# A change to a kernel

A Trainium2 kernel in raw Bass. Each change is traced through the code before it is run; then its result is given, and at the end why.

## The inputs

From the reference program:

~~~python
D_MODEL = 2048
BATCH = 1
SEQ = 256
DEPTH = 2
CHUNK = 64
N_MIXERS = 3
NORM_EPS = 1e-6
NEG = -1e30
D_FF = -(-8 * D_MODEL // (3 * 256)) * 256
CONV_WIDTH = 31
MLA_HEADS = D_MODEL // 128
Q_LORA_RANK = 512
KV_LORA_RANK = 512
QK_NOPE_DIM = 128
QK_ROPE_DIM = 64
V_HEAD_DIM = 128
MLA_ROPE_THETA = 10000.0
Q_BLOCK = 128
SWA_HEAD_DIM = 64
SWA_HEADS = D_MODEL // SWA_HEAD_DIM
SWA_KV_HEADS = SWA_HEADS // 8
WINDOW = 128
WINDOW_CHUNKS = WINDOW // CHUNK
SWA_ROPE_THETA = 150000.0
N_CONV_LAYERS = len(range(0, DEPTH, N_MIXERS))
N_MLA_LAYERS = len(range(1, DEPTH, N_MIXERS))
N_SWA_LAYERS = len(range(2, DEPTH, N_MIXERS))
kernel_name = 'hybrid_chunk_causal_conv_mla_swa_encoder'
~~~

The reference program's inputs, by name, type and shape:

~~~text
x: float32 [1, 256, 2048]
positions: int32 [1, 256]
attn_norm_g: float32 [2, 2048]
ffn_norm_g: float32 [2, 2048]
final_norm_g: float32 [2048]
conv_w_pw1: float32 [1, 2048, 4096]
conv_b_pw1: float32 [1, 4096]
conv_w_dw: float32 [1, 31, 2048]
conv_b_dw: float32 [1, 2048]
conv_ln_g: float32 [1, 2048]
conv_ln_b: float32 [1, 2048]
conv_w_pw2: float32 [1, 2048, 2048]
conv_b_pw2: float32 [1, 2048]
mla_w_dq: float32 [1, 2048, 512]
mla_q_norm_g: float32 [1, 512]
mla_w_uq: float32 [1, 512, 3072]
mla_w_dkv: float32 [1, 2048, 576]
mla_kv_norm_g: float32 [1, 512]
mla_w_ukv: float32 [1, 512, 4096]
mla_w_o: float32 [1, 2048, 2048]
swa_w_qkv: float32 [0, 2048, 2560]
swa_b_qkv: float32 [0, 2560]
swa_sinks: float32 [0, 32]
swa_w_o: float32 [0, 2048, 2048]
swa_b_o: float32 [0, 2048]
ffn_w_gate: float32 [2, 2048, 5632]
ffn_w_up: float32 [2, 2048, 5632]
ffn_w_down: float32 [2, 5632, 2048]
~~~

## The kernel

This version passes the check below. Parts that the changes do not touch are left out, as marked.

~~~python
from contextlib import ExitStack
import numpy as np
import concourse.bass as bass
from concourse import mybir
from concourse.alu_op_type import AluOpType as ALU
F32 = mybir.dt.float32
F32R = mybir.dt.float32r
I32 = mybir.dt.int32
ACT = mybir.ActivationFunctionType
AX = mybir.AxisListType
P = 128
D = 2048
S = 256
TT = S // P
KT = D // P
DFF = 5632
CH = 512
GK = 4
KG = KT // GK
RING = 4
LANDED = 64
EPS = 1e-6
TAPS = 31
HALO = TAPS - 1
# ... lines 25 to 34 stand in the diff
VD = 128
LORA = 512
LT = LORA // P
QH = NOPE + ROPE
KVH = NOPE + VD
# ... lines 40 to 43 left out
G_PW1 = 0
G_PW2 = G_PW1 + 2 * CC * KG
G_FFN0 = G_PW2 + CC * KG
G_DQ = G_FFN0 + 3 * FC * KG
G_DKV = G_DQ + KG
G_KR = G_DKV + KG
# ... lines 50 to 56 stand in the diff
TWO_PI = 2 * PI_DIGITS / 10 ** 59
TURN_BITS = 12
TURN_PIECES = 5
def turn_pieces():
    q = 10 ** 59 * 2 ** (TURN_BITS * TURN_PIECES) // (2 * PI_DIGITS)
    out = []
    for j in range(TURN_PIECES):
        shift = TURN_BITS * (TURN_PIECES - 1 - j)
        out.append(float(((q >> shift) & (2 ** TURN_BITS - 1)) * 2.0 ** (shift - TURN_BITS * TURN_PIECES)))
    return out
def encoder(nc, x, positions, attn_norm_g, ffn_norm_g, final_norm_g, conv_w_pw1, conv_b_pw1, conv_w_dw,
# ... lines 68 to 70 left out
    with ctx:
        def sb(name, shape, dt=F32):
            return ctx.enter_context(nc.sbuf_tensor(name, shape, dt))
        def sem(name):
            return ctx.enter_context(nc.semaphore(name))
# ... lines 76 to 89 stand in the diff
        vec_col = sb("vec_col", [P, R_ALL])
        bias1_col = sb("bias1_col", [P, 2 * KT])
        rlat = sb("rlat", [P, 2])
        rcomb = sb("rcomb", [P, 2])
        ssq = sb("ssq", [P, TT, CC])
        cosT = sb("cosT", [P, S])
        sinT = sb("sinT", [P, S])
        freq = sb("freq", [P, 1])
# ... lines 98 to 100 left out
        bn = sb("bn", [P, TT, HALVES, 6])
# ... lines 102 to 106 left out
        ps = ctx.enter_context(nc.psum_tensor("ps", [P, 8, 512], F32))
        vec_row = scratch[0:R_ALL, 1024:1024 + P]
        bias1_row = scratch[0:2 * KT, 1024 + P:1024 + 2 * P]
        tap_row = scratch[0:4 * TAPS, 1024 + 2 * P:1024 + 6 * P].rearrange("p (q c) -> p q c", q=4)
        ang, a_top, a_low, frac, turns, whole, pos_f, pos_i = [scratch[:, S * n:S * n + S] for n in range(8)]
        vbuf = scratch[:, 0:CM * (S + HALO)].rearrange("p (m s) -> p m s", m=CM)
# ... lines 113 to 128 stand in the diff
        ff_h = scratch[:, 1024:2048].rearrange("p (t f) -> p t f", t=TT)
        qT = scratch[:, 0:512].rearrange("p (a s) -> p a s", a=2)
        kT = scratch[:, 512:1024].rearrange("p (a s) -> p a s", a=2)
        v_sb = scratch[:, 1024:1536].rearrange("p (t f) -> p t f", t=TT)
# ... lines 133 to 149 left out
        def hi32(ap):
            return ap.bitcast(F32)
        x_in = [sem(f"x_in{t}") for t in range(TT)]
        warm = sem("warm")
        small_in = sem("small_in")
        bias2_in = sem("bias2_in")
# ... lines 156 to 162 stand in the diff
        vec_t = sem("vec_t")
        vec_done = sem("vec_done")
        chain = sem("chain")
        turn_ready = sem("turn_ready")
        rope_ready = sem("rope_ready")
        sq_act = sem("sq_act")
        rstd_ready = sem("rstd_ready")
# ... lines 170 to 175 stand in the diff
        glu_done = sem("glu_done")
        conv_step = sem("conv_step")
        diag_done = sem("diag_done")
        row_done = sem("row_done")
        conv_tr = sem("conv_tr")
        z_done = sem("z_done")
        z_sig_done = sem("z_sig_done")
        z_act_done = sem("z_act_done")
        out_added = sem("out_added")
# ... lines 185 to 193 left out
        pos_in = sem("pos_in")
# ... lines 195 to 209 left out
        rows_act = sem("rows_act")
        rows_dve = sem("rows_dve")
        stored = sem("stored")
# ... lines 213 to 224 stand in the diff
            return [(vec_row[R_ATTN:R_ATTN + 32, :], attn_norm_g.rearrange("l (t p) -> (l t) p", p=P)),
                    (vec_row[R_FFN:R_FFN + 32, :], ffn_norm_g.rearrange("l (t p) -> (l t) p", p=P)),
                    (vec_row[R_LNG:R_LNG + KT, :], rows(conv_ln_g[0])), (vec_row[R_LNB:R_LNB + KT, :], rows(conv_ln_b[0])),
# ... lines 228 to 230 left out
                    (freq[:, :], inv_freq)]
        block = ctx.enter_context(nc.Block())
        @block.sync
# ... lines 234 to 240 stand in the diff
            def tile_rows(w, rows, cols):
                return w.rearrange("(k p) n -> p k n", p=P)[:, rows, cols]
            x_t = x[0].rearrange("(t p) d -> p t d", p=P)
            small = small_inputs()
# ... lines 245 to 274 stand in the diff
                def up(g, c, i=None, per=0):
                    base = 0 if i is None else i * CH
                    for n, w in ((0, wg), (1, wu)):
# ... lines 278 to 280 left out
                def down(g, c, i=None, per=0):
                    base = 0 if i is None else i * CH
# ... lines 283 to 316 left out
            for t in range(TT):
                sp.wait_ge(rows_dve, t + 1)
                sp.dma_start(out_t[:, t, D // 2:], ytmp[:, t, D // 2:]).then_inc(stored, 16)
            sp.wait_ge(stored, 16 * 2 * TT)
        @block.gpsimd
        def _(pool):
            pool.memset(ident[:, :], 0.0).then_inc(consts, 1)
# ... lines 324 to 348 stand in the diff
            swap2 = swap.rearrange("p (h r) -> p h r", h=2)
            pool.tensor_scalar(swap2[:, :, 0:half], eye[:, :, half:ROPE], -1.0, None, ALU.mult).then_inc(swaps, 1)
            pool.tensor_copy(swap2[:, :, half:ROPE], eye[:, :, 0:half]).then_inc(swaps, 1)
            pool.wait_ge(swaps, 2)
            for n in range(2):
                pool.tensor_copy(twice[:, ROPE * n:ROPE * n + ROPE], ident[0:ROPE, 0:ROPE]).then_inc(swaps, 1)
# ... lines 355 to 360 left out
            for idx, (n, t) in enumerate(FINAL):
                pool.wait_ge(out_added, ADDED[5] + TT * CC * (FC - 1) + idx + 1)
                pool.tensor_tensor(ytmp[:, t, CH * n:CH * n + CH], resid[:, t, CH * n:CH * n + CH],
                                   row_bc[:, CH * n:CH * n + CH], ALU.mult).then_inc(scaled_g, 1)
        @block.scalar
        def _(act):
            small = small_inputs()
            for n in range(len(small) // 2, len(small)):
                act.dma_start(*small[n]).then_inc(small_in, 16)
            act.wait_ge(consts, 2)
            act.activation(esum[:, 0:1], ident[:, 0:1], ACT.Square).then_inc(warm, 1)
            act.wait_ge(warm, 1)
# ... lines 373 to 379 stand in the diff
                act.wait_ge(x_in[0], 16)
                act.activation(ytmp[:, 0, :], resid[:, 0, :], ACT.Square, accum_out=stat[:, 0:1]).then_inc(sq_act, 1)
# ... lines 382 to 397 stand in the diff
                    if kk % 2 == 0:
                        act.wait_ge(x_tr, XT[norm] + k // 2 + 1)
                    act.activation(x_hi[:, k, :], ps[:, TBANK[norm][n] + kk // 2, S * (kk % 2):S * (kk % 2) + S],
                                   ACT.Copy, scale=vec_col[:, gain + k:gain + k + 1]).then_inc(xhi_done, 1)
            def norm(norm, gain, done=0):
                for n in range(done, CC):
                    chunk_hi(norm, n, gain)
# ... lines 405 to 469 stand in the diff
            def square(g0):
                for j in range(3):
                    hi(g0 + 4 + j)
                with act.Fori(0, CC - 1) as i:
                    for j in range(KG):
                        hi(g0 + 7 + j, i, KG)
            act.wait_ge(xlo_done, norm_counts(1) + KT)
            act.dma_start(pos_i.bitcast(I32), positions[0:1, :].to_broadcast([P, S])).then_inc(pos_in, 16)
            square(G_PW2)
            def ffn(l, g0):
                hi(g0 + 3)
                def gate_sig(used, i=None):
                    for t in range(TT):
                        act.wait_ge(group_used, val(used, i, 12))
                        act.activation(ff_sig[:, t, :], ps[:, t, :], ACT.Sigmoid,
                                       scale=rstd[:, t:t + 1]).then_inc(ff_sig_done, 1)
# ... lines 486 to 582 left out
            for idx, (n, t) in enumerate(FINAL):
# ... lines 584 to 587 left out
                if (n, t) in TILE_END:
                    act.wait_ge(scaled_g, idx + 1)
                    act.wait_ge(rstd_ready, RSTD[6] + t)
                    act.activation(ytmp[:, t, 0:D // 2], ytmp[:, t, 0:D // 2], ACT.Copy,
                                   scale=rstd[:, t:t + 1]).then_inc(rows_act, 1)
                    act.wait_ge(rows_act, t + 1)
                    act.dma_start(out_t[:, t, 0:D // 2], ytmp[:, t, 0:D // 2]).then_inc(stored, 16)
        @block.vector
        def _(dve):
            links = [0]
            def link(ins):
                links[0] += 1
# ... lines 600 to 606 stand in the diff
                link(dve.tensor_scalar(newton[:, c].bitcast(I32), stat[:, c].bitcast(I32), 1, None, ALU.logical_shift_right))
                link(dve.tensor_scalar(root[:, c].bitcast(I32), newton[:, c].bitcast(I32), -1.0, float(0x5F3759DF),
                                       ALU.mult, ALU.add))
                for step in range(3):
                    link(dve.scalar_tensor_tensor(newton[:, c], root[:, c], -0.5, root[:, c], ALU.mult, ALU.mult))
                    link(dve.tensor_tensor(newton[:, c], newton[:, c], stat[:, c], ALU.mult))
                    last = dve.scalar_tensor_tensor(root[:, c], newton[:, c], 1.5, root[:, c], ALU.add, ALU.mult)
# ... lines 614 to 619 left out
            def chunk_lo(norm, n, gain):
                for kk in range(GK):
                    k = GK * n + kk
                    if kk % 2 == 0:
                        dve.wait_ge(xhi_done, norm_counts(norm) + k + 2)
                    dve.scalar_tensor_tensor(x_lo[:, k, :], ps[:, TBANK[norm][n] + kk // 2, S * (kk % 2):S * (kk % 2) + S],
                                             vec_col[:, gain + k:gain + k + 1], hi32(x_hi[:, k, :]),
                                             ALU.mult, ALU.subtract).then_inc(xlo_done, 1)
# ... lines 628 to 632 left out
            def first_norm(gain):
                link(dve.tensor_tensor_reduce(out=ytmp[:, 1, 0:D // 2], in0=resid[:, 1, 0:D // 2], in1=resid[:, 1, 0:D // 2],
                                              scale=1.0, scalar=0.0, op0=ALU.mult, op1=ALU.add, accum_out=stat[:, 1:2]))
# ... lines 636 to 640 left out
                for n in range(CC):
                    dve.tensor_scalar(ytmp[:, 1, CH * n:CH * n + CH], resid[:, 1, CH * n:CH * n + CH], rstd[:, 1:2],
                                      None, ALU.mult).then_inc(y_dve, 1)
                dve.wait_ge(vec_t, 1)
                dve.tensor_copy(vec_col[:, :], ps[:, 6, 0:R_ALL]).then_inc(vec_done, 1)
# ... lines 646 to 653 stand in the diff
                dve.wait_ge(out_added, ADDED[norm])
                square_sum(norm)
# ... lines 656 to 658 left out
            dve.wait_ge(y_act, CC)
            dve.wait_ge(y_dve, CC)
# ... lines 661 to 710 stand in the diff
            link(dve.tensor_scalar(stat[:, :], mv[:, :, 1], EPS, None, ALU.add))
            link(inv_sqrt())
            dve.scalar_tensor_tensor(shift[:, :], mv[:, :, 0], -1.0, rstd[:, :], ALU.mult, ALU.mult).then_inc(rstd_ready, 1)
# ... lines 714 to 738 stand in the diff
                        if i is None:
                            cols, src = slice(0, CH), ps[:, t, :]
                        else:
# ... lines 742 to 776 stand in the diff
                    cols = slice(CH * n, CH * n + CH)
                    dve.tensor_tensor(resid[:, t, cols], resid[:, t, cols], ps[:, 4 + (2 * n + t) % 4, :],
                                      ALU.add).then_inc(out_added, 1)
                    if (n, t) in TILE_END:
# ... lines 781 to 783 left out
                        inv_sqrt(c=slice(t, t + 1)).then_inc(rstd_ready, 1)
                        dve.wait_ge(rstd_ready, RSTD[6] + t)
                        dve.wait_ge(scaled_g, idx + 1)
                        dve.tensor_scalar(ytmp[:, t, D // 2:], ytmp[:, t, D // 2:], rstd[:, t:t + 1], None,
                                          ALU.mult).then_inc(rows_dve, 1)
# ... lines 789 to 953 left out
        def _(pe):
            def w_rows(tensor, slot, cols=CH):
                return tensor[:, slot, 0:(GK * CH // cols) * cols].rearrange("p (k n) -> p k n", n=cols)
            def product(dst, pairs, first, last, skip=False):
                for n, (lhsT, rhs) in enumerate(pairs):
                    ins = pe.matmul(dst, lhsT, rhs, start=first and n == 0, stop=last and n == len(pairs) - 1,
                                    skip_group_check=skip)
                return ins
# ... lines 962 to 988 left out
            def residual_transposes(norm, n, added):
                pe.wait_ge(out_added, added + TT * (n + 1))
                for b in range(2):
                    for kk in range(2):
                        for t in range(TT):
                            k = GK * n + 2 * b + kk
                            ins = pe.transpose(ps[:, TBANK[norm][n] + b, S * kk + P * t:S * kk + P * t + P],
                                               resid[:, t, P * k:P * k + P], ident[:, :])
                    ins.then_inc(x_tr, 1)
            pe.wait_ge(small_in, 16 * 10)
            pe.wait_ge(consts, 2)
            pe.transpose(ps[:, 6, 0:R_ALL], vec_row, ident[0:R_ALL, 0:R_ALL])
            pe.transpose(ps[:, 6, P:P + 2 * KT], bias1_row, ident[0:2 * KT, 0:2 * KT])
            for q in range(4):
                ins = pe.transpose(ps[:, 7, 4 * TAPS * q:4 * TAPS * q + 4 * TAPS], tap_row[:, q, :],
# ... lines 1004 to 1062 stand in the diff
                for j in range(KG):
                    if between is not None and j == KG - 1:
                        between()
                    token_group(g0 + j, None, 0, j, [ps[:, t, :] for t in range(TT)], x_hi, x_lo, GK * j, KG,
                                x_count=x_count)
                with pe.Fori(0, CC - 1) as i:
                    dst = [ps[:, bass.ds(i * TT + TT + t, 1), :].rearrange("p b n -> p (b n)") for t in range(TT)]
                    for j in range(KG):
                        token_group(g0 + KG + j, i, KG, j, dst, x_hi, x_lo, GK * j, KG)
# ... lines 1072 to 1251 left out
            KEYS = (slice(0, P), slice(P, 2 * P), slice(2 * P, 3 * P))
# ... lines 1253 to 1269 left out
XT = {0: 0, 1: KT // 2, 2: KT, 3: 3 * KT // 2, 5: 2 * KT}
TBANK = {0: (0, 2, 4, 6), 2: (0, 2, 4, 6), 3: (2, 0, 2, 4), 5: (0, 2, 4, 6)}
# ... lines 1272 to 1295 left out
~~~

## The check

Each version is built for the chip and then run in the instruction-level simulator with its race detector on. The run must end, and the outputs must be finite and agree with the reference within bounds. A version can fail by a data race, a semaphore race, a deadlock, NaN or inf, wrong values, a read of memory that it has not written, or a refusal by the build. The simulator fills memory that was never written with NaN and refuses most reads of bytes that still belong to an earlier tile. The race detector takes semaphore waits and drains, with what follows from them, as order. Queue order serves between TensorE's matmuls and transposes, except in the row-tile case below; on another engine it does not order a compute instruction's write after an earlier compute instruction's read, whatever the distance. It also counts as data races, when nothing orders them, two engines on one PSUM bank and 32-partition quadrant, reads included; two matmuls from different row tiles of one tiling mode into one bank and quadrant; and two Pool instructions in which different Q7 cores both read or both write the same 16 partitions, the cores being counted from each operand's start partition. A wait on an engine's compute instruction covers its earlier compute instructions. Most reads of SBUF or PSUM bytes last written under another tensor's name are refused, padding included.

## Change 1, to the kernel above

~~~diff
--- before.py
+++ after.py
@@ -25,10 +25,8 @@
 CC = D // CH
 CM = CH // P
 HALVES = 2 * CC
-PE_TAPS = 3
 PE_TAPS_LAST = 14
-DIAG_MORE = 2 * (PE_TAPS_LAST - PE_TAPS) - 2 * TT - (D // P - 2 * PE_TAPS)
-DVE_STEPS = 2 * (TAPS - PE_TAPS)
+DVE_STEPS = 2 * TAPS
 HEADS = 16
 NOPE = 128
 ROPE = 64
@@ -50,7 +48,6 @@
 G_ATT = G_KR + 1
 G_WO = G_ATT + 2 * PAIRS
 G_FFN1 = G_WO + CC * KG
-POOL_LO = G_FFN0 + 3
 R_ATTN, R_FFN, R_LNG, R_LNB, R_BDW, R_QN, R_KVN = 0, 32, 64, 80, 96, 112, 116
 R_ALL = 120
 PI_DIGITS = 314159265358979323846264338327950288419716939937510582097494
@@ -76,14 +73,18 @@
         resid = sb("resid", [P, TT, D])
         ytmp = sb("ytmp", [P, TT, D])
         x_hi = sb("x_hi", [P, KT, S], F32R)
+        with nc.sbuf_tensor("x_f", [P, KT, S], F32) as x_f:
+            pass
         x_lo = sb("x_lo", [P, KT, S], F32R)
         raw = sb("raw", [P, RING, GK * CH])
         w_hi = sb("w_hi", [P, RING, GK * CH], F32R)
+        with nc.sbuf_tensor("below_diag", [P, 2, GK * CH], F32):
+            with nc.sbuf_tensor("diag_last", [P, 2, PE_TAPS_LAST, P], F32) as diag_last:
+                pass
         w_lo = sb("w_lo", [P, RING, GK * CH], F32R)
         a_hi = sb("a_hi", [P, 2, LT, S], F32R)
         a_lo = sb("a_lo", [P, 2, LT, S], F32R)
         row_bc = sb("row_bc", [P, D])
-        diag_more = sb("diag_more", [P, DIAG_MORE, P])
         scratch = sb("scratch", [P, 3584])
         ident = sb("ident", [P, P])
         tap_col = sb("tap_col", [P, TAPS, KT])
@@ -113,16 +114,6 @@
         o = CM * (S + HALO)
         acc = scratch[:, o:o + CM * S].rearrange("p (m s) -> p m s", m=CM)
         glu_sig = scratch[:, o + CM * S:o + 2 * CM * S].rearrange("p (m s) -> p m s", m=CM)
-        taps = scratch[:, o + 2 * CM * S:o + 2 * CM * S + TAPS * CM].rearrange("p (w m) -> p w m", m=CM)
-        diag = row_bc[:, 0:4 * PE_TAPS * P].rearrange("p (u w c) -> p u w c", u=4, c=P)
-        slots = [diag_more[:, w, :] for w in range(DIAG_MORE)] + \
-                [ytmp[:, t, D - P * n:D - P * n + P] for t in range(TT) for n in (1, 2)] + \
-                [row_bc[:, P * w:P * w + P] for w in range(2 * PE_TAPS, D // P)]
-        early = [slots[n * (PE_TAPS_LAST - PE_TAPS):(n + 1) * (PE_TAPS_LAST - PE_TAPS)] for n in range(2)]
-        late = [[diag[:, mm, w, :] for w in range(PE_TAPS)] for mm in range(2)]
-        diag_last = [early[mm] + late[mm] for mm in range(2)]
-        order_last = [(mm, w) for mm in range(2) for w in range(PE_TAPS_LAST - PE_TAPS)] + \
-                     [(mm, w) for mm in range(2) for w in range(PE_TAPS_LAST - PE_TAPS, PE_TAPS_LAST)]
         z_buf, z_sig, z_act = [scratch[:, 1024 * n:1024 * n + 1024].rearrange("p (b f) -> p b f", b=2)
                                for n in range(3)]
         ff_sig = scratch[:, 0:1024].rearrange("p (t f) -> p t f", t=TT)
@@ -156,7 +147,6 @@
         final_g_in = sem("final_g_in")
         raw_in = [sem(f"raw_in{n}") for n in range(RING)]
         hi_done = sem("hi_done")
-        lo_pool = sem("lo_pool")
         lo_dve = sem("lo_dve")
         group_used = sem("group_used")
         consts = sem("consts")
@@ -170,6 +160,8 @@
         y_act = sem("y_act")
         y_dve = sem("y_dve")
         x_tr = sem("x_tr")
+        xf_act = sem("xf_act")
+        xf_dve = sem("xf_dve")
         xhi_done = sem("xhi_done")
         xlo_done = sem("xlo_done")
         glu_sig_done = sem("glu_sig_done")
@@ -213,12 +205,9 @@
         def val(n0, i=None, per=0):
             return n0 if i is None else i * per + n0
         def wait_lo(eng, g, i=None, per=0):
-            if g < POOL_LO:
-                eng.wait_ge(lo_pool, val(g + 1, i, per))
-            else:
-                eng.wait_ge(lo_dve, val(g - POOL_LO + 1, i, per))
+            eng.wait_ge(lo_dve, val(g - G_PW2 + 1, i, per))
         def norm_counts(n):
-            return KT * n
+            return KT * (n - 1)
         def small_inputs():
             def rows(v):
                 return v.rearrange("(t p) -> t p", p=P)
@@ -234,7 +223,9 @@
         def _(sp):
             def load(src, g, i=None, per=0, cols=CH, tiles=GK):
                 slot = g % RING
-                if g >= RING:
+                if g < G_PW2 + RING:
+                    sp.wait_ge(group_used, g - RING + 1)
+                else:
                     wait_lo(sp, g - RING, i, per)
                 sp.dma_start(raw[:, slot, 0:tiles * cols].rearrange("p (k n) -> p k n", k=tiles),
                              src).then_inc(raw_in[slot], LANDED)
@@ -245,30 +236,28 @@
             for t in range(TT):
                 sp.dma_start(resid[:, t, :], x_t[:, t, :]).then_inc(x_in[t], 16)
             w1 = conv_w_pw1[0].rearrange("(k p) (h n) -> p k h n", p=P, h=2)
-            def pw1_loads(c, i=None):
-                base = 0 if i is None else i * CH
-                for u in range(2):
+            def pw1_loads(s):
+                for j in range(KG):
+                    g = G_PW1 + KG * s + j
+                    slot = g % RING
+                    if g >= RING:
+                        sp.wait_ge(group_used, g - RING + 1)
+                    dst = raw[:, slot, :].rearrange("p (k h n) -> p k h n", k=GK, h=2)
+                    for h in range(2):
+                        if s == 0 and j == 1 and h == 0:
+                            for n in range(len(small) // 2):
+                                sp.dma_start(*small[n]).then_inc(small_in, 16)
+                            sp.wait_ge(small_in, 16 * 10)
+                        sp.dma_start(dst[:, :, h, :], w1[:, GK * j:GK * j + GK, h, CH // 2 * s:CH // 2 * (s + 1)]
+                                     ).then_inc(raw_in[slot], LANDED // 2)
+            for s in range(HALVES):
+                pw1_loads(s)
+            def square_loads(w, g0):
+                for j in range(KG):
+                    load(tile_rows(w, slice(GK * j, GK * j + GK), slice(0, CH)), g0 + j)
+                with sp.Fori(0, CC - 1) as i:
                     for j in range(KG):
-                        g = G_PW1 + 2 * KG * c + KG * u + j
-                        slot = g % RING
-                        if g >= RING:
-                            wait_lo(sp, g - RING, i, 2 * KG)
-                        dst = raw[:, slot, :].rearrange("p (k h n) -> p k h n", k=GK, h=2)
-                        for h in range(2):
-                            if i is None and c == 0 and u == 0 and j == 1 and h == 0:
-                                for n in range(len(small) // 2):
-                                    sp.dma_start(*small[n]).then_inc(small_in, 16)
-                                sp.wait_ge(small_in, 16 * 10)
-                            sp.dma_start(dst[:, :, h, :],
-                                         w1[:, GK * j:GK * j + GK, h, bass.ds(base + CH * c + CH // 2 * u, CH // 2)]
-                                         ).then_inc(raw_in[slot], LANDED // 2)
-            pw1_loads(0)
-            with sp.Fori(0, CC - 1) as i:
-                pw1_loads(1, i)
-            def square_loads(w, g0):
-                with sp.Fori(0, CC) as i:
-                    for j in range(KG):
-                        load(tile_rows(w, slice(GK * j, GK * j + GK), bass.ds(i * CH, CH)), g0 + j, i, KG)
+                        load(tile_rows(w, slice(GK * j, GK * j + GK), bass.ds(i * CH + CH, CH)), g0 + KG + j, i, KG)
             square_loads(conv_w_pw2[0], G_PW2)
             def ffn_loads(l, g0):
                 wg, wu, wd = ffn_w_gate[l], ffn_w_up[l], ffn_w_down[l]
@@ -324,25 +313,6 @@
             pool.wait_ge(consts, 1)
             pool.affine_select(out=ident[:, :], in_=ident[:, :], compare_op=ALU.not_equal, fill=1.0, base=0,
                                pattern=[[-1, P]], channel_multiplier=1).then_inc(consts, 1)
-            def lo(g, i=None, per=0):
-                pool.wait_ge(hi_done, val(g + 1, i, per))
-                pool.tensor_tensor(w_lo[:, g % RING, :], raw[:, g % RING, :], hi32(w_hi[:, g % RING, :]),
-                                   ALU.subtract).then_inc(lo_pool, 1)
-            for g in range(RING):
-                lo(g)
-            with pool.Fori(0, G_PW2 // RING) as i:
-                for g in range(RING):
-                    lo(RING + g, i, RING)
-            for b in range(KT // 2):
-                pool.wait_ge(xhi_done, norm_counts(1) + 2 * b + 2)
-                pool.tensor_tensor(x_lo[:, 2 * b:2 * b + 2, :].rearrange("p k s -> p (k s)"), z_act[:, b % 2, :],
-                                   hi32(x_hi[:, 2 * b:2 * b + 2, :]).rearrange("p k s -> p (k s)"),
-                                   ALU.subtract).then_inc(xlo_done, 2)
-            with pool.Fori(0, CC - 1) as i:
-                for g in range(RING):
-                    lo(G_PW2 + RING + g, i, RING)
-            for g in range(G_FFN0, POOL_LO):
-                lo(g)
             pool.wait_ge(rstd_ready, RSTD[3])
             half = ROPE // 2
             eye = ident[:, :].rearrange("p (h r) -> p h r", h=2)
@@ -373,7 +343,7 @@
             def hi(g, i=None, per=0):
                 slot = g % RING
                 act.wait_ge(raw_in[slot], val(LANDED * (g // RING + 1), i, LANDED * per // RING))
-                if g >= RING:
+                if g >= G_PW2 + RING:
                     act.wait_ge(group_used, val(g - RING + 1, i, per))
                 act.activation(w_hi[:, slot, :], raw[:, slot, :], ACT.Copy).then_inc(hi_done, 1)
             def first_norm(gain):
@@ -382,16 +352,16 @@
                 act.wait_ge(x_in[1], 16)
                 act.activation(ytmp[:, 1, D // 2:], resid[:, 1, D // 2:], ACT.Square, accum_out=ssq[:, 1, 0:1]).then_inc(sq_act, 1)
                 act.dma_start(row_bc[:, :], conv_b_pw2[0:1, :].to_broadcast([P, D])).then_inc(bias2_in, 16)
-                hi(0)
                 act.wait_ge(rstd_ready, 1)
                 for n in range(CC):
                     act.activation(ytmp[:, 0, CH * n:CH * n + CH], resid[:, 0, CH * n:CH * n + CH], ACT.Copy,
                                    scale=rstd[:, 0:1]).then_inc(y_act, 1)
                 act.wait_ge(vec_done, 1)
-                for n in range(CC):
-                    chunk_hi(0, n, gain)
-                    if n == 0:
-                        hi(1)
+                for b in range(0, KT // 2, 2):
+                    act.wait_ge(x_tr, b + 1)
+                    for k in (2 * b, 2 * b + 1):
+                        act.activation(x_f[:, k, :], ps[:, b, S * (k % 2):S * (k % 2) + S], ACT.Copy,
+                                       scale=vec_col[:, gain + k:gain + k + 1]).then_inc(xf_act, 1)
             def chunk_hi(norm, n, gain):
                 for kk in range(GK):
                     k = GK * n + kk
@@ -405,65 +375,55 @@
                 act.wait_ge(out_added, ADDED[norm])
                 act.activation(ytmp[:, 0, :], resid[:, 0, :], ACT.Square, accum_out=stat[:, 0:1]).then_inc(sq_act, 1)
             first_norm(R_ATTN)
-            hi(2)
-            hi(3)
             act.wait_ge(vec_done, 3)
-            def diagonals(s, i=None):
+            for mm in range(2):
+                for w in range(PE_TAPS_LAST):
+                    act.activation(diag_last[:, mm, w, :], ident[:, :], ACT.Copy,
+                                   scale=tap_col[:, w, KT - 2 + mm:KT - 1 + mm]).then_inc(diag_done, 1)
+            def gate_sigmoid(s):
+                u = s % 2
+                act.wait_ge(group_used, G_PW1 + KG * s + KG)
+                if s >= 2:
+                    act.wait_ge(glu_done, 2 * (s - 1))
                 for mm in range(2):
-                    for w in range(PE_TAPS):
-                        col = bass.ds((0 if i is None else i * CM) + 2 * s + mm, 1)
-                        act.activation(diag[:, 2 * (s % 2) + mm, w, :], ident[:, :], ACT.Copy,
-                                       scale=tap_col[:, w, col]).then_inc(diag_done, 1)
-            def diagonals_last(which):
-                for mm, w in which:
-                    act.activation(diag_last[mm][w], ident[:, :], ACT.Copy,
-                                   scale=tap_col[:, w, KT - 2 + mm:KT - 1 + mm]).then_inc(diag_done, 1)
-            def rows_out(s, i=None):
-                base = 0 if i is None else i * CH
+                    col = KT + 2 * s + mm
+                    act.activation(glu_sig[:, 2 * u + mm, :], ps[:, 2 * u + 1, S * mm:S * mm + S], ACT.Sigmoid,
+                                   bias=bias1_col[:, col:col + 1]).then_inc(glu_sig_done, 1)
+            def rows_out(s):
                 for t in range(TT):
-                    act.wait_ge(conv_tr, val(TT * s + t + 1, i, 2 * TT))
-                    act.activation(ytmp[:, t, bass.ds(base + CH // 2 * s, CH // 2)], ps[:, 4 + 2 * (s % 2) + t, 0:CH // 2],
+                    act.wait_ge(conv_tr, TT * s + t + 1)
+                    act.activation(ytmp[:, t, CH // 2 * s:CH // 2 * (s + 1)], ps[:, 4 + 2 * (s % 2) + t, 0:CH // 2],
                                    ACT.Copy).then_inc(row_done, 1)
-            def conv_half(s, i=None):
-                u = s % 2
-                if s >= HALVES - 2:
-                    n = PE_TAPS_LAST - PE_TAPS
-                    diagonals_last(order_last[n * u:n * u + n])
-                for j in range(KG):
-                    hi(G_PW1 + KG * s + 4 + j, i, 2 * KG)
-                act.wait_ge(group_used, val(G_PW1 + KG * s + KG, i, 2 * KG))
-                if s >= 2:
-                    act.wait_ge(glu_done, val((CM + 1) * (s // 2 - 1) + 2 * u + 3, i, CM + 1))
-                for mm in range(2):
-                    col = bass.ds((0 if i is None else i * CM) + KT + 2 * s + mm, 1)
-                    act.activation(glu_sig[:, 2 * u + mm, :], ps[:, 2 * u + 1, S * mm:S * mm + S], ACT.Sigmoid,
-                                   bias=bias1_col[:, col]).then_inc(glu_sig_done, 1)
-                if s == 0:
-                    act.wait_ge(out_added, TT)
-                if s < HALVES - 1:
-                    diagonals(s, i)
+            for s in range(HALVES - 1):
+                gate_sigmoid(s)
                 if s > 0:
-                    rows_out(s - 1, i)
-            conv_half(0)
-            conv_half(1)
-            with act.Fori(0, CC - 2) as i:
-                conv_half(2, i)
-                conv_half(3, i)
-            conv_half(HALVES - 2)
-            conv_half(HALVES - 1)
-            diagonals_last(order_last[2 * (PE_TAPS_LAST - PE_TAPS):])
+                    rows_out(s - 1)
+            hi(G_PW2)
+            hi(G_PW2 + 1)
+            gate_sigmoid(HALVES - 1)
+            rows_out(HALVES - 2)
+            hi(G_PW2 + 2)
+            hi(G_PW2 + 3)
             rows_out(HALVES - 1)
             act.wait_ge(rstd_ready, 2)
             for c in range(CC):
                 act.activation(ytmp[:, 0, CH * c:CH * c + CH], ytmp[:, 0, CH * c:CH * c + CH], ACT.Identity,
                                bias=shift[:, 0:1], scale=rstd[:, 0:1]).then_inc(y_act, 1)
-            def z_sigmoid(b):
+            def gain_and_sigmoid(b):
+                act.wait_ge(x_tr, XT[1] + b + 1)
+                if b >= 2:
+                    act.wait_ge(z_act_done, b - 1)
+                for kk in range(2):
+                    k = 2 * b + kk
+                    act.activation(z_buf[:, b % 2, S * kk:S * kk + S], ps[:, b, S * kk:S * kk + S], ACT.Identity,
+                                   bias=vec_col[:, R_LNB + k:R_LNB + k + 1],
+                                   scale=vec_col[:, R_LNG + k:R_LNG + k + 1]).then_inc(z_done, 1)
                 act.wait_ge(z_done, 2 * b + 2)
                 act.activation(z_sig[:, b % 2, :], z_buf[:, b % 2, :], ACT.Sigmoid).then_inc(z_sig_done, 1)
-            z_sigmoid(0)
+            gain_and_sigmoid(0)
             for b in range(KT // 2):
                 if b < KT // 2 - 1:
-                    z_sigmoid(b + 1)
+                    gain_and_sigmoid(b + 1)
                 act.wait_ge(z_act_done, b + 1)
                 act.activation(x_hi[:, 2 * b:2 * b + 2, :].rearrange("p k s -> p (k s)"), z_act[:, b % 2, :],
                                ACT.Copy).then_inc(xhi_done, 2)
@@ -600,7 +560,7 @@
                 ins.then_inc(chain, 1)
                 dve.wait_ge(chain, links[0])
             def lo(g, i=None, per=0):
-                dve.wait_ge(hi_done, val(g + 1, i, per))
+                dve.wait_ge(hi_done, val(g - G_PW2 + 1, i, per))
                 dve.tensor_tensor(w_lo[:, g % RING, :], raw[:, g % RING, :], hi32(w_hi[:, g % RING, :]),
                                   ALU.subtract).then_inc(lo_dve, 1)
             def inv_sqrt(root=rstd, c=slice(0, TT)):
@@ -646,8 +606,11 @@
                 dve.tensor_copy(bias1_col[:, :], ps[:, 6, P:P + 2 * KT]).then_inc(vec_done, 1)
                 dve.tensor_copy(tap_col[:, :, :].rearrange("p w t -> p (w t)"), ps[:, 7, 0:TAPS * KT]).then_inc(vec_done, 1)
                 dve.wait_ge(vec_done, 3)
-                for n in range(CC):
-                    chunk_lo(0, n, gain)
+                for b in range(1, KT // 2, 2):
+                    dve.wait_ge(x_tr, b + 1)
+                    for k in (2 * b, 2 * b + 1):
+                        dve.tensor_scalar(x_f[:, k, :], ps[:, b, S * (k % 2):S * (k % 2) + S],
+                                          vec_col[:, gain + k:gain + k + 1], None, ALU.mult).then_inc(xf_dve, 1)
             def norm(norm, gain, done=0):
                 for n in range(done, CC):
                     chunk_lo(norm, n, gain)
@@ -661,50 +624,41 @@
             for t in range(TT):
                 dve.tensor_tensor(resid[:, t, :], resid[:, t, :], row_bc[:, :], ALU.add).then_inc(out_added, 1)
             dve.memset(vbuf[:, :, 0:HALO], 0.0).then_inc(conv_step, 1)
-            def conv_chunk(c, i=None):
-                steps = 1 + 2 * DVE_STEPS * c
-                tile0 = (0 if i is None else i * CM) + CM * c
-                dve.wait_ge(conv_step, val(steps, i, 2 * DVE_STEPS))
-                dve.tensor_copy(taps, tap_col[:, :, bass.ds(tile0, CM)]).then_inc(glu_done, 1)
-                for u in range(2):
-                    s = 2 * c + u
-                    w0 = PE_TAPS if s < HALVES - 1 else PE_TAPS_LAST
-                    dve.wait_ge(group_used, val(G_PW1 + KG * s + KG, i, 2 * KG))
-                    if s >= 2:
-                        dve.wait_ge(conv_tr, val(TT * (s - 1), i, 2 * TT))
+            def conv_half(s):
+                u = s % 2
+                w0 = 0 if s < HALVES - 1 else PE_TAPS_LAST
+                dve.wait_ge(group_used, G_PW1 + KG * s + KG)
+                for mm in range(2):
+                    m, tile = 2 * u + mm, 2 * s + mm
+                    dve.wait_ge(glu_sig_done, tile + 1)
+                    dve.scalar_tensor_tensor(vbuf[:, m, HALO:], ps[:, 2 * u, S * mm:S * mm + S],
+                                             bias1_col[:, tile:tile + 1], glu_sig[:, m, :],
+                                             ALU.add, ALU.mult).then_inc(glu_done, 1)
+                if s >= 2:
+                    dve.wait_ge(conv_tr, TT * (s - 1))
+                for w in range(w0, TAPS):
+                    if s == HALVES - 2 and w == TAPS - 8:
+                        lo(G_PW2)
                     for mm in range(2):
-                        m = 2 * u + mm
-                        dve.wait_ge(glu_sig_done, val(CM * c + m + 1, i, CM))
-                        dve.scalar_tensor_tensor(vbuf[:, m, HALO:], ps[:, 2 * u, S * mm:S * mm + S],
-                                                 bias1_col[:, bass.ds(tile0 + m, 1)], glu_sig[:, m, :],
-                                                 ALU.add, ALU.mult).then_inc(glu_done, 1)
-                    for w in range(w0, TAPS):
-                        for mm in range(2):
-                            m = 2 * u + mm
-                            if w == w0:
-                                dve.wait_ge(glu_done, val((CM + 1) * c + m + 2, i, CM + 1))
-                                dve.tensor_scalar(acc[:, m, :], vbuf[:, m, w:w + S], taps[:, w, m:m + 1],
-                                                  vec_col[:, bass.ds(tile0 + R_BDW + m, 1)],
-                                                  ALU.mult, ALU.add).then_inc(conv_step, 1)
-                                continue
-                            dve.wait_ge(conv_step, val(steps + DVE_STEPS * u + 2 * (w - w0) + mm - 1, i,
-                                                       2 * DVE_STEPS))
-                            dve.scalar_tensor_tensor(acc[:, m, :], vbuf[:, m, w:w + S], taps[:, w, m:m + 1], acc[:, m, :],
-                                                     ALU.mult, ALU.add).then_inc(conv_step, 1)
-                    if s > 0:
-                        row_stats(s - 1, i)
-            def row_stats(s, i=None):
-                half0 = (0 if i is None else i * 2) + s
-                base = (0 if i is None else i * CH) + CH // 2 * s
+                        m, tile = 2 * u + mm, 2 * s + mm
+                        if w == w0:
+                            dve.wait_ge(glu_done, tile + 1)
+                            dve.tensor_scalar(acc[:, m, :], vbuf[:, m, w:w + S], tap_col[:, w, tile:tile + 1],
+                                              vec_col[:, R_BDW + tile:R_BDW + tile + 1],
+                                              ALU.mult, ALU.add).then_inc(conv_step, 1)
+                            continue
+                        dve.wait_ge(conv_step, 1 + DVE_STEPS * s + 2 * (w - w0) + mm - 1)
+                        dve.scalar_tensor_tensor(acc[:, m, :], vbuf[:, m, w:w + S], tap_col[:, w, tile:tile + 1],
+                                                 acc[:, m, :], ALU.mult, ALU.add).then_inc(conv_step, 1)
+                if s > 0:
+                    row_stats(s - 1)
+            def row_stats(s):
                 for t in range(TT):
-                    dve.wait_ge(row_done, val(TT * s + t + 1, i, 2 * TT))
-                    last = dve.bn_stats(bn[:, t, bass.ds(half0, 1), :].rearrange("p h s -> p (h s)"),
-                                        ytmp[:, t, bass.ds(base, CH // 2)])
+                    dve.wait_ge(row_done, TT * s + t + 1)
+                    last = dve.bn_stats(bn[:, t, s, :], ytmp[:, t, CH // 2 * s:CH // 2 * (s + 1)])
                 return last
-            conv_chunk(0)
-            with dve.Fori(0, CC - 2) as i:
-                conv_chunk(1, i)
-            conv_chunk(CC - 1)
+            for s in range(HALVES):
+                conv_half(s)
             link(row_stats(HALVES - 1))
             for t in range(TT):
                 link(dve.bn_aggr(mv[:, t, :], bn[:, t, :, :].rearrange("p c s -> p (c s)")))
@@ -714,25 +668,74 @@
             for c in range(CC):
                 dve.tensor_scalar(ytmp[:, 1, CH * c:CH * c + CH], ytmp[:, 1, CH * c:CH * c + CH], mv[:, 1, 0:1],
                                   rstd[:, 1:2], ALU.subtract, ALU.mult).then_inc(y_dve, 1)
-            def gain_and_bias(b):
-                dve.wait_ge(x_tr, XT[1] + b + 1)
-                if b >= 2:
-                    dve.wait_ge(z_act_done, b - 1)
-                for kk in range(2):
-                    k = 2 * b + kk
-                    dve.tensor_scalar(z_buf[:, b % 2, S * kk:S * kk + S], ps[:, b, S * kk:S * kk + S],
-                                      vec_col[:, R_LNG + k:R_LNG + k + 1], vec_col[:, R_LNB + k:R_LNB + k + 1],
-                                      ALU.mult, ALU.add).then_inc(z_done, 1)
-            gain_and_bias(0)
-            for b in range(KT // 2):
-                if b < KT // 2 - 1:
-                    gain_and_bias(b + 1)
+            def silu(b):
                 dve.wait_ge(z_sig_done, b + 1)
                 if b >= 2:
                     dve.wait_ge(xlo_done, norm_counts(1) + 2 * b - 2)
                 dve.tensor_tensor(z_act[:, b % 2, :], z_buf[:, b % 2, :], z_sig[:, b % 2, :],
                                   ALU.mult).then_inc(z_act_done, 1)
-            def square(g0, split=True):
+            silu(0)
+            for b in range(KT // 2):
+                if b < KT // 2 - 1:
+                    silu(b + 1)
+                dve.wait_ge(xhi_done, norm_counts(1) + 2 * b + 2)
+                dve.tensor_tensor(x_lo[:, 2 * b:2 * b + 2, :].rearrange("p k s -> p (k s)"), z_act[:, b % 2, :],
+                                  hi32(x_hi[:, 2 * b:2 * b + 2, :]).rearrange("p k s -> p (k s)"),
+                                  ALU.subtract).then_inc(xlo_done, 2)
+                if b % 2 == 0 and b // 2 < KG - 1:
+                    lo(G_PW2 + b // 2 + 1)
+            def rope_angle():
+                dve.wait_ge(xlo_done, norm_counts(1) + KT)
+                dve.wait_ge(pos_in, 16)
+                link(dve.tensor_copy(pos_f, pos_i.bitcast(I32)))
+                link(dve.tensor_scalar(ang, pos_f, freq[:, 0:1], None, ALU.mult))
+                link(dve.tensor_scalar(a_top.bitcast(I32), ang.bitcast(I32), -4096, None, ALU.bitwise_and))
+                link(dve.tensor_tensor(a_low, ang, a_top, ALU.subtract))
+                link(dve.memset(turns, 0.0))
+            def rope_turns(n):
+                piece = turn_pieces()[TURN_PIECES - 1 - n]
+                for part in (a_low, a_top):
+                    link(dve.tensor_scalar(whole.bitcast(I32), part, piece, None, ALU.mult))
+                    link(dve.scalar_tensor_tensor(frac, part, piece, whole.bitcast(I32), ALU.mult, ALU.subtract))
+                    link(dve.tensor_tensor(turns, turns, frac, ALU.add))
+            def rope_reduced(quarter, dst, n):
+                magic = 1.5 * 2.0 ** 23
+                link(dve.tensor_scalar(frac, turns, quarter, None, ALU.add))
+                link(dve.tensor_scalar(whole, frac, magic, magic, ALU.add, ALU.subtract))
+                link(dve.tensor_tensor(frac, frac, whole, ALU.subtract))
+                link(dve.tensor_scalar(frac, frac, TWO_PI, None, ALU.mult))
+                dve.tensor_scalar(dst[:, :], frac, 3.1415925, -3.1415925, ALU.min, ALU.max).then_inc(turn_ready, 1)
+                dve.wait_ge(turn_ready, n)
+            def add_block(g0, n):
+                for t in range(TT):
+                    dve.wait_ge(group_used, g0 + KG * n + KG)
+                    cols = slice(CH * n, CH * n + CH)
+                    dve.tensor_tensor(resid[:, t, cols], resid[:, t, cols], ps[:, TT * n + t, :],
+                                      ALU.add).then_inc(out_added, 1)
+            dve.wait_ge(out_added, TT)
+            lo(G_PW2 + 4)
+            rope_angle()
+            lo(G_PW2 + 5)
+            rope_turns(0)
+            lo(G_PW2 + 6)
+            rope_turns(1)
+            add_block(G_PW2, 0)
+            for j in range(KG):
+                lo(G_PW2 + 7 + j)
+                if j < 3:
+                    rope_turns(2 + j)
+            add_block(G_PW2, 1)
+            lo(G_PW2 + 11)
+            rope_reduced(0.25, cosT, 1)
+            lo(G_PW2 + 12)
+            rope_reduced(0.0, sinT, 2)
+            lo(G_PW2 + 13)
+            lo(G_PW2 + 14)
+            add_block(G_PW2, 2)
+            for j in range(KG):
+                lo(G_PW2 + 15 + j)
+            add_block(G_PW2, 3)
+            def square(g0):
                 def add(i=None):
                     for t in range(TT):
                         dve.wait_ge(group_used, val(g0 + KG if i is None else g0 + 2 * KG, i, KG))
@@ -742,35 +745,13 @@
                             cols = bass.ds(i * CH + CH, CH)
                             src = ps[:, bass.ds(i * TT + TT + t, 1), :].rearrange("p b n -> p (b n)")
                         dve.tensor_tensor(resid[:, t, cols], resid[:, t, cols], src, ALU.add).then_inc(out_added, 1)
-                for j in range(3 if split else 0):
+                for j in range(3):
                     lo(g0 + 4 + j)
                 add()
                 with dve.Fori(0, CC - 1) as i:
-                    for j in range(KG if split else 0):
+                    for j in range(KG):
                         lo(g0 + 7 + j, i, KG)
                     add(i)
-            dve.wait_ge(out_added, TT)
-            dve.wait_ge(xlo_done, norm_counts(1) + KT)
-            dve.wait_ge(pos_in, 16)
-            link(dve.tensor_copy(pos_f, pos_i.bitcast(I32)))
-            link(dve.tensor_scalar(ang, pos_f, freq[:, 0:1], None, ALU.mult))
-            link(dve.tensor_scalar(a_top.bitcast(I32), ang.bitcast(I32), -4096, None, ALU.bitwise_and))
-            link(dve.tensor_tensor(a_low, ang, a_top, ALU.subtract))
-            link(dve.memset(turns, 0.0))
-            for piece in reversed(turn_pieces()):
-                for part in (a_low, a_top):
-                    link(dve.tensor_scalar(whole.bitcast(I32), part, piece, None, ALU.mult))
-                    link(dve.scalar_tensor_tensor(frac, part, piece, whole.bitcast(I32), ALU.mult, ALU.subtract))
-                    link(dve.tensor_tensor(turns, turns, frac, ALU.add))
-            magic = 1.5 * 2.0 ** 23
-            for quarter, dst in ((0.25, cosT), (0.0, sinT)):
-                link(dve.tensor_scalar(frac, turns, quarter, None, ALU.add))
-                link(dve.tensor_scalar(whole, frac, magic, magic, ALU.add, ALU.subtract))
-                link(dve.tensor_tensor(frac, frac, whole, ALU.subtract))
-                link(dve.tensor_scalar(frac, frac, TWO_PI, None, ALU.mult))
-                dve.tensor_scalar(dst[:, :], frac, 3.1415925, -3.1415925, ALU.min, ALU.max).then_inc(turn_ready, 1)
-                dve.wait_ge(turn_ready, 1 if dst is cosT else 2)
-            square(G_PW2, split=False)
             def final_rows_and_norm():
                 for idx, (n, t) in enumerate(FINAL):
                     dve.wait_ge(final_block, idx + 1)
@@ -1004,59 +985,54 @@
                                    ident[0:4 * TAPS, 0:4 * TAPS])
             ins.then_inc(vec_t, 1)
             transposes(0, 0)
-            def channel_half(s, i=None):
+            def channel_half(s):
                 u = s % 2
                 for j in range(KG):
                     if j == 1 and s >= 2:
-                        conv_rows(s - 2, i)
+                        conv_rows(s - 2)
                     g = G_PW1 + KG * s + j
-                    wait_lo(pe, g, i, 2 * KG)
-                    wh, wl = w_rows(w_hi, g % RING), w_rows(w_lo, g % RING)
+                    pe.wait_ge(raw_in[g % RING], LANDED * (g // RING + 1))
+                    w = w_rows(raw, g % RING)
                     if s == 0:
-                        pe.wait_ge(xlo_done, GK * (j + 1))
-                    if s >= 1 and j == 0:
-                        if s == 1:
-                            pe.wait_ge(xlo_done, GK * KG)
-                        else:
-                            pe.wait_ge(glu_done, val((CM + 1) * (s // 2 - 1) + 2 * u + 3, i, CM + 1))
+                        pe.wait_ge(xf_act, GK // 2 * (j + 1))
+                        pe.wait_ge(xf_dve, GK // 2 * (j + 1))
+                    if s >= 2 and j == 0:
+                        pe.wait_ge(glu_done, 2 * (s - 1))
                     for kk in range(GK):
                         k = GK * j + kk
                         for m in range(CM):
-                            cols = slice(P * m, P * m + P)
                             ins = product(ps[:, 2 * u + m // 2, S * (m % 2):S * (m % 2) + S],
-                                          [(wh[:, kk, cols], x_hi[:, k, :]), (wh[:, kk, cols], x_lo[:, k, :]),
-                                           (wl[:, kk, cols], x_hi[:, k, :])],
-                                          j == 0 and kk == 0 and m % 2 == 0, j == KG - 1 and kk == GK - 1, skip=True)
+                                          [(w[:, kk, P * m:P * m + P], x_f[:, k, :])],
+                                          k == 0 and m % 2 == 0, k == KT - 1, skip=True)
                     ins.then_inc(group_used, 1)
-            def conv_rows(s, i=None):
+            def conv_rows(s):
                 u = s % 2
-                last = s == HALVES - 1
-                pe.wait_ge(glu_done, val((CM + 1) * (s // 2) + 2 * u + 3, i, CM + 1))
-                for n, (mm, w) in enumerate(order_last if last else [(mm, w) for mm in range(2) for w in range(PE_TAPS)]):
-                    made = 2 * PE_TAPS * s + n + 1 + (PE_TAPS_LAST - PE_TAPS if s == HALVES - 2 else 0)
-                    pe.wait_ge(diag_done, val(made, i, 4 * PE_TAPS))
-                    rhs = diag_last[mm][w] if last else diag[:, 2 * u + mm, w, :]
-                    for t in range(TT):
-                        product(ps[:, 4 + 2 * u + t, P * mm:P * mm + P],
-                                [(vbuf[:, 2 * u + mm, w + P * t:w + P * t + P], rhs)], n == 0, False, skip=True)
-                if last:
-                    pe.wait_ge(conv_step, 1 + DVE_STEPS * s + 2 * (TAPS - PE_TAPS_LAST))
-                else:
-                    pe.wait_ge(conv_step, val(1 + DVE_STEPS * (s + 1), i, 2 * DVE_STEPS))
+                pe.wait_ge(conv_step, 1 + DVE_STEPS * (s + 1))
                 for t in range(TT):
                     for mm in range(2):
-                        ins = product(ps[:, 4 + 2 * u + t, P * mm:P * mm + P],
-                                      [(acc[:, 2 * u + mm, P * t:P * t + P], ident[:, :])], False, True, skip=True)
+                        ins = pe.transpose(ps[:, 4 + 2 * u + t, P * mm:P * mm + P], acc[:, 2 * u + mm, P * t:P * t + P],
+                                           ident[:, :])
                     ins.then_inc(conv_tr, 1)
-            channel_half(0)
-            channel_half(1)
-            with pe.Fori(0, CC - 2) as i:
-                channel_half(2, i)
-                channel_half(3, i)
-            channel_half(HALVES - 2)
-            channel_half(HALVES - 1)
+            def conv_rows_last():
+                s = HALVES - 1
+                pe.wait_ge(diag_done, 2 * PE_TAPS_LAST)
+                for mm in range(2):
+                    pe.wait_ge(glu_done, 2 * s + mm + 1)
+                    for w in range(PE_TAPS_LAST):
+                        for t in range(TT):
+                            product(ps[:, 6 + t, P * mm:P * mm + P],
+                                    [(vbuf[:, 2 + mm, w + P * t:w + P * t + P], diag_last[:, mm, w, :])],
+                                    mm == 0 and w == 0, False, skip=True)
+                pe.wait_ge(conv_step, 1 + DVE_STEPS * s + 2 * (TAPS - PE_TAPS_LAST))
+                for t in range(TT):
+                    for mm in range(2):
+                        ins = product(ps[:, 6 + t, P * mm:P * mm + P],
+                                      [(acc[:, 2 + mm, P * t:P * t + P], ident[:, :])], False, True, skip=True)
+                    ins.then_inc(conv_tr, 1)
+            for s in range(HALVES):
+                channel_half(s)
             conv_rows(HALVES - 2)
-            conv_rows(HALVES - 1)
+            conv_rows_last()
             pe.wait_ge(row_done, TT * HALVES)
             transposes(1, CC)
             def square(g0, x_count, between=None):
~~~

### Trace

1. Hunks in order.
   - Constants: `DVE_STEPS = 2 * TAPS` = 62; `PE_TAPS`, `DIAG_MORE` and `POOL_LO` go.
   - SBUF: `x_f` and `diag_last` are opened and closed before `x_lo` and `w_lo`; `diag_more` goes.
   - Views `taps`, `diag` and `slots` go.
   - Semaphores: `lo_pool` goes; `xf_act` and `xf_dve` come.
   - `wait_lo`, `norm_counts` are rebased on G_PW2 and norm 1.
   - SP: pw1 loads are unrolled and wait on `group_used`; square loads are split into first block and loop.
   - Pool: all `lo` and x_lo work goes.
   - ACT: `x_f` for even banks, diagonals once, sigmoids, rows, then LN gain and bias.
   - DVE: `x_f` for odd banks, unrolled conv, silu, x_lo, lo interleaved with rope and adds.
   - PE: fp32 product of `raw` and `x_f`, transposes of acc, tap matmuls only in the last half.

2. Aliases. `x_f` is 16*256*4 = 16384 B, exactly `x_lo`'s range. `below_diag` is 16384 B and `diag_last` 14336 B, so `diag_last` lies at bytes 16384..30720 of `w_lo`, slots 2 and 3 (8192 B each). Total space shrinks by 8*512 B. Slots 0 and 1 are free of diagonals.

3. Can a w_lo write hit live diagonals? G_PW2 = 32. `lo(G_PW2)` in half 6 writes slot 0, disjoint. `lo(G_PW2+1)` writes slot 1. `lo(G_PW2+2)` comes at b=2, after `row_stats(HALVES - 1)` waited row_done 16, which follows conv_tr 16, raised after the last tap matmul. Each `lo` fills its whole slot, so no read meets `diag_last` bytes. `x_lo` is written after DVE waited group_used 32, past the last `x_f` read.

4. x_f production. ACT handles b=0,2,4,6 and DVE b=1,3,5,7, two k each, 8 increments per semaphore. Half 0 with j=0 waits 2 and 2: k=0..3 exist and banks 0 and 1 have been read, just the banks it writes. At j=3 it waits 8 and 8. Half 1 writes banks 2 and 3, already read. ACT waits `vec_done` 1, DVE 3. Banks 6 and 7 against the small transposes depend on the left-out `transposes`, with DVE's copies in the same order as before.

5. Product layout. `raw` holds (k h n) with n=256; `w_rows` gives 512 columns, so m=0,1 are value and m=2,3 gate, going to banks 2u and 2u+1. Half s loads columns 256s, tiles 2s and 2s+1; biases are `tile` and `KT + 2 * s + mm`. The flag `k == 0 and m % 2 == 0` clears the bank once; m odd finds clear bits and overwrites, as the Trainium skill's PSUM page describes. All operands are fp32 in SBUF.

6. Raw ring. g=4 waits group_used 1; g=31 waits 28; g=32..35 wait 29..32. Each pw1 group posts 32+32, PE waits 64*(g//4+1): 64, 128, ..., 512. Slot 0 for g=32 needs 576 in `hi`. No two generations of a slot are in flight together, since the reload follows PE's use. For g=36, `wait_lo` wants lo_dve 1; in the loop i*4+j+1. DVE's lo follows hi_done, so both raw readers are covered.

7. Conv counts. s=0: memset makes conv_step 1; the w=0 operations wait glu_done 1 and 2, which also cover the memset. w=1, mm=0 waits 2, exactly memset plus acc 0. s=3: base 187, same pattern. s=7: w0=14, base 435, final 435+34=469; PE waits 1+434+34=469. Is vbuf overwritten under its own earlier reads? The last wait in half s-1 covers all of half s-2. acc's first write waits conv_tr 2(s-1), given by `conv_rows(s-2)`.

8. PSUM in the conv. `channel_half(s)` waits glu_done 2(s-1); DVE had waited glu_sig_done, so both readers of 2u and 2u+1 are finished. `conv_rows(s)` rewrites bank 4+2u+t after conv_step of half s, issued after `row_stats(s-2)` saw row_done, so ACT's old read is over. The t=0 read runs while PE writes t=1's bank. `conv_rows_last` begins after glu_done 15, later than row_stats(5), so banks 6 and 7 are free; start is set once per t, and mm=1 overwrites on clear bits. The tap split is 0..13 on PE, 14..30 plus bias on DVE.

9. Is there a cycle around half 6? DVE stops at `lo(G_PW2)` for hi_done 1. ACT reaches that hi after rows_out(5), which wants conv_tr 12 from conv_rows(5), in half 7 at j=1; that wants conv_step 373, complete. PE's half 7 at j=0 wants glu_done 12, complete. g=32 loads after group_used 29. `hi(G_PW2 + 1)` wants group 29, behind conv_rows(5) only. Then gate_sigmoid(7) runs. rows_out(6) needs conv_rows(6), which needs half 6 finished; its row_stats(5) has row_done 12. Nothing waits backwards. Middle halves: row_stats(s-1) needs conv_rows(s-1), inside half s+1, gated by glu_done 2s, already met.

10. LN stage. ACT writes z_buf b after z_act_done b-1, so silu(b-2) has read both z_buf and z_sig. DVE's silu(b) waits xlo_done 2b-2, the x_lo of b-2, which followed the x_hi read. ACT's gain(b+1) needs silu(b-1), always issued ahead. norm_counts(1)=0 matches xhi_done, which norm 0 no longer raises; norm 2 gets 16, also right. Scratch writes follow x_tr, hence all PE reads of vbuf and acc, and row_done.

11. lo coverage. Offsets: 0; 1,2,3 at b=0,2,4; 4,5,6; 7..10; 11; 12; 13,14; 15..18. That is 19 in order, joining the old DVE start at G_FFN0+3 = +19. hi gives 0..3, 4..6, 7..18. add_block(0) wants groups +0..+3; lo(+10) needs hi after group +6; add_block(1) wants +4..+7; lo(+14) needs group +10; add_block(3) wants +12..+15, all lo done. No stall.

12. Rope: pieces index 4-n for n=0..4, the old reversed order; turn_ready 1 then 2. pos_i is loaded after xlo_done 16, when z buffers are read out. add_block reads banks 2n+t while PE writes others. PE's first block writes banks 0 and 1 only once k=0 and k=1 exist; ACT read those banks before that. The `between` hook and RSTD lie in left-out lines and are not judged. The Pool's remaining work keeps its `rstd_ready` wait, and its removed waits served only removed work.

13. Weighing: no fault was found on the printed lines. The riskiest new access is `diag_last` inside w_lo slots 2 and 3, closed by `act.wait_ge(conv_tr, TT * s + t + 1)` feeding `row_done` ahead of `lo(G_PW2 + b // 2 + 1)`. The forecast is a pass, with some doubt left for the unseen lines.

Verdict before the run: it passes the check (chance of passing: 86 in 100).

### Result

The version passed the check. It also gave the right result on a Trainium2 chip.

## Why change 1 passed

A near version deadlocked:

~~~text
DeadlockException: Deadlock detected!
simulate(): machine quiescent with 46 timeline(s) still parked — deadlock:
  core 0 I-2493: parked on SemWait { wait: SyncWait { sync_type: semaphore, id: 110, ant_name: Some("hi_done"), wait_mode: sem_ge_imm, wait_value: Some(33), wait_reg: None }, receive_overhead_ns: 7 }
  core 0 I-4430: parked on SemWait { wait: SyncWait { sync_type: semaphore, id: 130, ant_name: Some("conv_step"), wait_mode: sem_ge_imm, wait_value: Some(435), wait_reg: None }, receive_overhead_ns: 29 }
[cut]
~~~

From that version to this one:

~~~diff
--- before.py
+++ after.py
@@ -561,5 +561,5 @@
                 dve.wait_ge(chain, links[0])
             def lo(g, i=None, per=0):
-                dve.wait_ge(hi_done, val(g + 1, i, per))
+                dve.wait_ge(hi_done, val(g - G_PW2 + 1, i, per))
                 dve.tensor_tensor(w_lo[:, g % RING, :], raw[:, g % RING, :], hi32(w_hi[:, g % RING, :]),
                                   ALU.subtract).then_inc(lo_dve, 1)
~~~

The most exposed point is the rebasing of `hi_done`. Groups G_PW1 to G_PW2 - 1, 32 of them, no longer get a `hi`; PE multiplies `raw` directly. The first increment of `hi_done` therefore belongs to G_PW2, and `dve.wait_ge(hi_done, val(g - G_PW2 + 1, i, per))` asks for 1 at `lo(G_PW2)`.

The near version kept `g + 1`, which is 33, the value in its message. `lo(G_PW2)` sits inside DVE's half 6 at `w == TAPS - 8`. DVE parks there, so half 6 never completes. `conv_rows(HALVES - 2)` on PE waits for 1 + 62*7 = 435, the message's `conv_step` value. ACT can raise `hi_done` only to 2, through `hi(G_PW2)` and `hi(G_PW2 + 1)`, before `rows_out(HALVES - 2)` needs that PE work. The waits form a cycle. That the two printed waits belong to DVE and PE is read from the code; the message prints only semaphores and values.

In the passing version, value 1 comes from `hi(G_PW2)`, which needs only `group_used` 29 and `rows_out(5)`. `conv_rows(5)` needs 373, reached when half 5 ends. The rule, that a wait needs that many increments, comes from the code; the message confirms it.

The trace in hindsight. The forecast was right. Step 9 decided it: it took the `lo(G_PW2)` wait as `hi_done` 1 and followed its supply back without a cycle. Step 11 matched the later `lo` and `hi` calls.

Step 9 has one number to read with care: "`hi(G_PW2 + 1)` wants group 29" names the group g = 29, not the count in `group_used`. Its load is g = 33 and waits for `group_used` 33 - 4 + 1 = 30, reached in half 7 at j = 1, still behind `conv_rows(5)`, so the conclusion stands.

Step 4 left banks 6 and 7 to the left-out `transposes`, and step 12 left `between` and RSTD open. The passing run settles these for the checker, and the chip gave the right result. Step 13 named the `diag_last` alias as riskiest, while the near failure was in the count.

To carry over. When a change removes the first increments of a counting semaphore, recompute the base of every wait on it, and for a wait placed inside another engine's loop trace how many increments can arrive before that loop must finish.
